# A change to a kernel

A Trainium2 kernel in Tile. Each change is traced through the code before it is run; then its result is given, and at the end why.

## The inputs

From the reference program:

~~~python
D_MODEL = 1024
BATCH = 1
SEQ = 512
DEPTH = 2
N_MIXERS = 2
N_SSD = (DEPTH + 1) // 2
N_GMLP = DEPTH // 2
SSD_EXPAND = 2
SSD_INNER = SSD_EXPAND * D_MODEL
SSD_HEADDIM = 64
SSD_HEADS = SSD_INNER // SSD_HEADDIM
SSD_GROUPS = 8
SSD_STATE = 128
SSD_CONV_DIM = SSD_INNER + 2 * SSD_GROUPS * SSD_STATE
SSD_IN_DIM = 2 * SSD_INNER + 2 * SSD_GROUPS * SSD_STATE + SSD_HEADS
CONV_K = 4
CHUNK = 128
DT_MIN = 0.001
DT_MAX = 0.1
GMLP_INNER = 2 * D_MODEL
GMLP_GROUPS = 16
GMLP_GROUP_DIM = GMLP_INNER // GMLP_GROUPS
GMLP_CHUNK = 128
FFN_DIM = int(math.ceil((8 * D_MODEL / 3) / 256) * 256)
PLE_DIM = 256
RMS_EPS = 1e-6
LN_EPS = 1e-5
kernel_name = 'hybrid_ssd_gmlp_trunk'
_first_inputs = setup_inputs
_narrow_inputs = setup_inputs
~~~

The reference program's inputs, by name, type and shape:

~~~text
x: float32 [1, 512, 1024]
p: float32 [2, 1, 512, 256]
norm_mix: float32 [2, 1024]
norm_ffn: float32 [2, 1024]
ssd_w_in: float32 [1, 1024, 6176]
ssd_conv_w: float32 [1, 4, 4096]
ssd_conv_b: float32 [1, 4096]
ssd_dt_bias: float32 [1, 32]
ssd_a_log: float32 [1, 32]
ssd_d: float32 [1, 32]
ssd_norm_w: float32 [1, 2048]
ssd_w_out: float32 [1, 2048, 1024]
gmlp_w_in: float32 [1, 1024, 4096]
gmlp_b_in: float32 [1, 4096]
gmlp_ln_w: float32 [1, 2048]
gmlp_ln_b: float32 [1, 2048]
gmlp_w_s: float32 [1, 16, 128, 128]
gmlp_b_s: float32 [1, 16, 128]
gmlp_w_out: float32 [1, 2048, 1024]
ffn_w_gate: float32 [2, 1024, 2816]
ffn_w_up: float32 [2, 1024, 2816]
ffn_w_down: float32 [2, 2816, 1024]
ple_w_proj: float32 [2, 256, 1024]
ple_norm: float32 [2, 1024]
ple_gate_norm: float32 [2, 1024]
ple_w_gate: float32 [2, 1024, 1024]
final_norm: float32 [1024]
~~~

## The kernel

This version passes the check below.

~~~python
from contextlib import ExitStack
import concourse.bass as bass
import concourse.tile as tile
from concourse import mybir
from concourse.masks import make_identity
from concourse._compat import with_exitstack
F32 = mybir.dt.float32
F32R = mybir.dt.float32r
AF = mybir.ActivationFunctionType
ALU = mybir.AluOpType
P = 128
S = 512
DM = 1024
KD = DM // P
FF = 2816
NCH = 4
SI = 2048
RMS_EPS = 1e-6
LN_EPS = 1e-5
PRI = 400
def f32(ap):
    return ap.bitcast(F32)
class Weights:
    def __init__(self, tc, raw_pool, hl_pool, ahead=2):
        self.tc, self.nc, self.raw_pool, self.hl_pool, self.ahead = tc, tc.nc, raw_pool, hl_pool, ahead
        self.raws, self.units = [], []
        self.loaded = self.split = self.taken = 0
        self.tiles = {}
    def add(self, dmas, views):
        r = len(self.raws)
        self.raws.append([dmas, None])
        for v in views:
            self.units.append((r, v))
    def _load(self, r):
        while self.loaded <= min(r, len(self.raws) - 1):
            raw = self.raw_pool.tile([P, 2048], F32, tag="wraw", name=f"wraw{self.loaded}")
            for dst, src in self.raws[self.loaded][0]:
                self.nc.sync.dma_start(out=dst(raw), in_=src)
            self.raws[self.loaded][1] = raw
            self.loaded += 1
    def _split(self, i):
        nc = self.nc
        while self.split <= min(i, len(self.units) - 1):
            n = self.split
            r, view = self.units[n]
            self._load(r + 1)
            src = view(self.raws[r][1])
            a, b = src.shape[1], src.shape[2]
            hi = self.hl_pool.tile([P, 1024], F32R, tag="whi", name=f"whi{n}")
            lo = self.hl_pool.tile([P, 1024], F32R, tag="wlo", name=f"wlo{n}")
            hi = hi[:, : a * b].rearrange("p (a b) -> p a b", b=b)
            lo = lo[:, : a * b].rearrange("p (a b) -> p a b", b=b)
            nc.scalar.activation(hi, src, AF.Copy)
            nc.vector.tensor_tensor(lo, src, f32(hi), op=ALU.subtract)
            self.tiles[n] = (hi, lo)
            self.split += 1
    def get(self, n=1):
        i = self.taken
        with self.tc.high_priority(offset=PRI):
            self._split(i + max(n, self.ahead))
        self.taken += n
        return [self.tiles.pop(i + j) for j in range(n)]
@with_exitstack
def trunk(ctx: ExitStack, tc: tile.TileContext, x, p, norm_mix, norm_ffn, ssd_w_in, ssd_conv_w,
          ssd_conv_b, ssd_dt_bias, ssd_a_log, ssd_d, ssd_norm_w, ssd_w_out, gmlp_w_in, gmlp_b_in,
          gmlp_ln_w, gmlp_ln_b, gmlp_w_s, gmlp_b_s, gmlp_w_out, ffn_w_gate, ffn_w_up, ffn_w_down,
          ple_w_proj, ple_norm, ple_gate_norm, ple_w_gate, final_norm, out):
    nc = tc.nc
    act = nc.scalar.activation
    tt = nc.vector.tensor_tensor
    stt = nc.vector.scalar_tensor_tensor
    mm = nc.tensor.matmul
    cp = ctx.enter_context(tc.tile_pool(name="cp", bufs=1))
    hp = ctx.enter_context(tc.tile_pool(name="hp", bufs=1))
    raw_pool = ctx.enter_context(tc.tile_pool(name="wr", bufs=2))
    hl_pool = ctx.enter_context(tc.tile_pool(name="wh", bufs=3))
    wk = ctx.enter_context(tc.tile_pool(name="wk", bufs=1))
    psp = ctx.enter_context(tc.tile_pool(name="psp", bufs=8, space=bass.MemoryType.PSUM))
    names = iter(range(10**6))
    BUFS = {"zs": 4, "acc": 2, "xsT": 4, "BT": 1, "CT": 2, "Btok": 1, "xdt": 2, "xdd": 1,
            "prev": 1, "x3": 1, "rhi": 1, "rlo": 1, "lm": 2, "cbm": 1, "yt": 1, "u": 2, "sq": 2, "rs": 2}
    def work(tag, dt=F32):
        return wk.tile([P, S], dt, tag=tag, name=f"{tag}_{next(names)}", bufs=BUFS[tag])
    def slot(tag, dt=F32):
        return hp.tile([P, S], dt, tag=tag, name=f"{tag}_{next(names)}")
    sets = ["x", "g"]
    def xslot(k):
        return slot(f"{sets[0]}h{k}", F32R), slot(f"{sets[0]}l{k}", F32R)
    def gslot(k):
        return slot(f"{sets[1]}h{k}", F32R), slot(f"{sets[1]}l{k}", F32R)
    def bank():
        return psp.tile([P, S], F32, tag="ps", name=f"ps_{next(names)}")
    W = Weights(tc, raw_pool, hl_pool)
    def add_cols(src, col, kb, cols, units=None):
        v = src.rearrange("(k p) n -> p k n", p=P)
        W.add([(lambda t, kb=kb, cols=cols: t[:, : kb * cols].rearrange("p (k n) -> p k n", n=cols),
                v[:, :, col : col + cols])],
              [lambda t, kb=kb, cols=cols, m=m: t[:, : kb * cols].rearrange("p (k n) -> p k n", n=cols)
               [:, :, m * P : (m + 1) * P] for m in range(cols // P)])
    def add_proj(i):
        v = ple_w_proj[i].rearrange("(k p) n -> p k n", p=P)
        W.add([(lambda t: t.rearrange("p (k n) -> p k n", n=DM), v)],
              [lambda t, m=m: t.rearrange("p (k n) -> p k n", n=DM)[:, :, m * S : (m + 1) * S] for m in range(2)])
    def add_rows(src, row, kb):
        v = src[row * P : (row + kb) * P].rearrange("(k p) n -> p k n", p=P)
        W.add([(lambda t: t.rearrange("p (k n) -> p k n", n=DM), v)],
              [lambda t, m=m: t.rearrange("p (k n) -> p k n", n=DM)[:, :, m * S : (m + 1) * S] for m in range(2)])
    w_in0 = ssd_w_in[0]
    w_in0v = w_in0.rearrange("(k p) n -> p k n", p=P)
    def add_ffn(i):
        for part in FFN_PARTS:
            if i and part[0] == 8:
                add_proj(1)
            for j in range(part[0], part[1], 2):
                add_cols(ffn_w_gate[i], j * P, KD, 256)
                add_cols(ffn_w_up[i], j * P, KD, 256)
            kb = part[1] - part[0]
            for m in range(4):
                add_cols(ffn_w_down[i][part[0] * P : part[1] * P], m * 256, kb, 256)
    FFN_PARTS = ((0, 8), (8, 16), (16, 22))
    def add_dt():
        v128 = lambda t: t[:, :1024].rearrange("p (k n) -> p k n", n=P)
        W.add([(lambda t: v128(t)[:, :, :32], w_in0v[:, :, 6144:6176]),
               (lambda t: v128(t)[:, :, 32:], w_in0v[:, :, 6048:6144])], [v128])
    def add_group(g):
        W.add([(lambda t: t.rearrange("p (k n) -> p k n", n=256)[:, :, :P], w_in0v[:, :, 4096 + g * P : 4096 + (g + 1) * P]),
               (lambda t: t.rearrange("p (k n) -> p k n", n=256)[:, :, P:], w_in0v[:, :, 5120 + g * P : 5120 + (g + 1) * P])],
              [lambda t, m=m: t.rearrange("p (k n) -> p k n", n=256)[:, :, m * P : (m + 1) * P] for m in range(2)])
        if g == 0:
            add_dt()
        if g == 5:
            for m in range(4):
                add_cols(ssd_w_out[0][0:1024], m * 256, 8, 256)
        add_cols(w_in0, 2048 + g * 256, KD, 256)
        add_cols(w_in0, g * 256, KD, 256)
    for g in range(8):
        add_group(g)
    add_proj(0)
    for m in range(4):
        add_cols(ssd_w_out[0][1024:1792], m * 256, 6, 256)
    add_rows(ssd_w_out[0], 14, 2)
    add_ffn(0)
    for m in range(4):
        add_cols(ple_w_gate[0], m * 256, KD, 256)
    for n in range(4):
        for h2 in range(2):
            v = gmlp_w_in[0][h2 * 512 : (h2 + 1) * 512, 2048 + n * 512 : 2048 + (n + 1) * 512]
            W.add([(lambda t: t.rearrange("p (k n) -> p k n", n=512), v.rearrange("(k p) n -> p k n", p=P))],
                  [lambda t, m=m: t.rearrange("p (k n) -> p k n", n=512)[:, 2 * m : 2 * m + 2] for m in range(2)])
    for half in range(2):
        for j in range(4):
            add_cols(gmlp_w_in[0], half * 1024 + j * 256, KD, 256)
        for m in range(4):
            add_cols(gmlp_w_out[0][half * 1024 : (half + 1) * 1024], m * 256, 8, 256)
    add_ffn(1)
    for m in range(4):
        add_cols(ple_w_gate[1], m * 256, KD, 256)
    ident = cp.tile([P, P], F32, name="ident")
    make_identity(nc, ident)
    ones = cp.tile([P, P], F32, name="ones")
    nc.vector.memset(ones, 1.0)
    U = cp.tile([P, P], F32, name="U")
    nc.gpsimd.memset(U, 1.0)
    nc.gpsimd.affine_select(out=U, in_=U, pattern=[[1, P]], compare_op=ALU.is_ge, fill=0.0, base=0, channel_multiplier=-1)
    Lm = work("yt")[:, :P]
    nc.gpsimd.memset(Lm, 1.0)
    nc.gpsimd.affine_select(out=Lm, in_=Lm, pattern=[[-1, P]], compare_op=ALU.is_gt, fill=0.0, base=0, channel_multiplier=1)
    Lr = cp.tile([P, P], F32R, name="Lr")
    nc.vector.tensor_copy(Lr, Lm)
    eps6 = cp.tile([P, 1], F32, name="eps6")
    nc.vector.memset(eps6, RMS_EPS)
    eps5 = cp.tile([P, 1], F32, name="eps5")
    nc.vector.memset(eps5, LN_EPS)
    rowN, rowA, rowB, rowC = work("rlo")[:, :P], work("Btok")[:, :P], work("cbm")[:, :P], work("prev")[:, :P]
    nc.scalar.dma_start(out=rowN[:16], in_=norm_mix.rearrange("i (b q) -> (i b) q", q=P))
    x_tok = []
    for c in range(NCH):
        a, b = slot(f"gh{2 * c}"), slot(f"gh{2 * c + 1}")
        nc.sync.dma_start(out=a, in_=x[0, c * P : (c + 1) * P, :S])
        nc.sync.dma_start(out=b, in_=x[0, c * P : (c + 1) * P, S:])
        x_tok.append((a, b))
    W._load(0)
    q = nc.gpsimd
    q.dma_start(out=rowA, in_=ssd_conv_w[0].rearrange("j (b q) -> (j b) q", q=P))
    nc.vector.memset(rowB[:32], 0.0)
    for dst, src in (((16, 32), norm_ffn.rearrange("i (b q) -> (i b) q", q=P)),
                     ((32, 64), ssd_conv_b[0].rearrange("(b q) -> b q", q=P)),
                     ((64, 80), ssd_norm_w[0].rearrange("(b q) -> b q", q=P)),
                     ((80, 96), ple_norm.rearrange("i (b q) -> (i b) q", q=P)),
                     ((112, 128), ple_gate_norm.rearrange("i (b q) -> (i b) q", q=P))):
        q.dma_start(out=rowB[dst[0] : dst[1]], in_=src)
    d2 = cp.tile([P, 2], F32, name="d2")
    q.dma_start(out=d2[96:112], in_=ssd_d[0].rearrange("(b h) -> b h", h=2))
    nc.gpsimd.tensor_copy(rowB[96:112].rearrange("b (h e) -> b h e", e=64),
                          d2[96:112].unsqueeze(2).to_broadcast([16, 2, 64]))
    dtb = cp.tile([P, 32], F32, name="dtb")
    alog = cp.tile([P, 32], F32, name="alog")
    q.dma_start(out=dtb, in_=ssd_dt_bias.partition_broadcast(P).rearrange("q o h -> q (o h)"))
    q.dma_start(out=alog, in_=ssd_a_log.partition_broadcast(P).rearrange("q o h -> q (o h)"))
    for dst, src in (((0, 8), final_norm.rearrange("(b q) -> b q", q=P)),
                     ((8, 24), gmlp_b_in[0, 0:2048].rearrange("(b q) -> b q", q=P)),
                     ((24, 40), gmlp_ln_w[0].rearrange("(b q) -> b q", q=P)),
                     ((40, 56), gmlp_ln_b[0].rearrange("(b q) -> b q", q=P))):
        q.dma_start(out=rowC[dst[0] : dst[1]], in_=src)
    p_tok = [None, None]
    def load_p(i):
        t = [slot("e6"), slot("e7")]
        for j in range(2):
            nc.gpsimd.dma_start(
                out=t[j].rearrange("q (c d) -> q c d", d=256),
                in_=p[i, 0, j * 256 : (j + 1) * 256].rearrange("(c q) d -> q c d", q=P))
        p_tok[i] = t
    def tr(ps, src):
        nc.tensor.transpose(ps, src, ident)
    pcols = cp.tile([P, 4, P], F32, name="pcols")
    def mm3(ps, wh, wl, xh, xl, start, stop):
        mm(ps, wl, xh, start=start, stop=False)
        mm(ps, wh, xl, start=False, stop=False)
        mm(ps, wh, xh, start=False, stop=stop)
    def split(src, hi, lo):
        act(hi, src, AF.Copy)
        tt(lo, src, f32(hi), op=ALU.subtract)
    def rstd_bcast(ps, eps):
        rs = work("rs")
        act(rs, ps, AF.Sqrt, bias=eps)
        nc.vector.reciprocal(rs, rs)
        return rs
    def ple_embed(i, spare):
        load_ps = bank()
        ph, pl = [], []
        for kb in range(2):
            ps = bank() if kb else load_ps
            for c in range(NCH):
                tr(ps[:, c * P : (c + 1) * P], p_tok[i][c // 2][:, (c % 2) * 256 + kb * P : (c % 2) * 256 + (kb + 1) * P])
            t = work("acc")
            nc.vector.tensor_copy(t, ps)
            h_, l_ = spare()
            split(t, h_, l_)
            ph.append(h_)
            pl.append(l_)
        E, accum = [], None
        for m2 in range(2):
            (wh, wl), = W.get()
            for mi in range(4):
                m = m2 * 4 + mi
                ps = bank()
                for k in range(2):
                    mm3(ps, wh[:, k, mi * P : (mi + 1) * P], wl[:, k, mi * P : (mi + 1) * P], ph[k], pl[k], k == 0, k == 1)
                e = slot(f"e{m}")
                act(e, ps, AF.Identity, scale=pcol(80 + i * 8 + m))
                accum = sq_accum(ps, accum, m)
                E.append(e)
        def finish():
            rs = stat(accum, eps6)
            for m in range(8):
                nc.gpsimd.tensor_tensor(E[m], E[m], rs, op=ALU.mult)
        return E, finish
    def sq_accum(src, accum, k, scale=1.0 / 32):
        sq = work("sq")
        act(sq, src, AF.Square, scale=scale)
        if accum is None:
            return sq
        nc.gpsimd.tensor_tensor(sq, sq, accum, op=ALU.add)
        return sq
    def stat(accum, eps):
        ps = bank()
        mm(ps, ones, accum, start=True, stop=True)
        return rstd_bcast(ps, eps)
    def pcol(n):
        return pcols[:, 1, n : n + 1]
    def pcolC(n):
        return pcols[:, 2, n : n + 1]
    def pcolN(n):
        return pcols[:, 3, n : n + 1]
    def to_columns(j, rows, n):
        ps = bank()
        nc.tensor.transpose(ps[:, :n], rows[:n], ident[:n, :n])
        nc.vector.tensor_copy(pcols[:, j, :n], ps[:, :n])
    H = [None] * KD
    Xh, Xl = [None] * KD, [None] * KD
    ss = cp.tile([P, NCH], F32, name="ss")
    ss2 = cp.tile([P, NCH, 2], F32, name="ss2")
    for c in range(NCH):
        for hf in range(2):
            dump = work("u")
            act(dump, x_tok[c][hf], AF.Square, scale=1.0 / 32, accum_out=ss2[:, c, hf : hf + 1])
    tt(ss, ss2[:, :, 0], ss2[:, :, 1], op=ALU.add)
    rtok = cp.tile([P, NCH], F32, name="rtok")
    act(rtok, ss, AF.Sqrt, bias=eps6)
    nc.vector.reciprocal(rtok, rtok)
    diag = work("xdd")
    for c in range(NCH):
        nc.vector.tensor_scalar_mul(diag[:, c * P : (c + 1) * P], ident, rtok[:, c : c + 1])
    ps = bank()
    mm(ps, ones, diag, start=True, stop=True)
    rs = work("rs")
    act(rs, ps, AF.Copy)
    to_columns(3, rowN, 16)
    for k in range(KD):
        ps = bank()
        for c in range(NCH):
            tr(ps[:, c * P : (c + 1) * P], x_tok[c][k // 4][:, (k % 4) * P : (k % 4 + 1) * P])
        H[k] = slot(f"h{k}")
        act(H[k], ps, AF.Copy)
        t = work("acc")
        stt(t, H[k], pcolN(k), rs, op0=ALU.mult, op1=ALU.mult)
        Xh[k], Xl[k] = xslot(k)
        act(Xh[k], t, AF.Copy)
        (nc.gpsimd if k % 2 else nc.vector).tensor_tensor(Xl[k], t, f32(Xh[k]), op=ALU.subtract)
    to_columns(0, rowA, P)
    to_columns(1, rowB, P)
    to_columns(2, rowC, 56)
    class Norm:
        def __init__(self, col, tok=None, swap=False):
            self.col, self.tok, self.accum, self.rs = col, tok, None, None
            if swap:
                nonlocal Xh, Xl
                Xh, Xl = [None] * KD, [None] * KD
                sets.reverse()
        def block(self, k):
            w = self.col(k)
            Xh[k], Xl[k] = xslot(k)
            act(Xh[k], H[k], AF.Identity, scale=w)
            stt(Xl[k], H[k], w, f32(Xh[k]), op0=ALU.mult, op1=ALU.subtract)
            self.accum = sq_accum(H[k], self.accum, k)
        def rstd(self):
            if self.rs is None:
                if self.tok is not None:
                    rstd_tok(self.accum, self.tok)
                self.rs = stat(self.accum, eps6)
            return self.rs
    def rstd_tok(accum, dst):
        ps = bank()
        for c in range(NCH):
            mm(ps[:, 2 * c : 2 * c + 2], accum[:, c * P : (c + 1) * P], ones[:, :2], start=True, stop=True)
        act(dst.rearrange("q c o -> q (c o)"), ps[:, : 2 * NCH], AF.Sqrt, bias=eps6)
        nc.vector.reciprocal(dst, dst)
    def gemm(n, KB, hi, lo, evac, outer=0, before=None):
        m = 0
        while m < n:
            cnt = outer if m == 0 and outer > 1 else 1
            us = W.get(cnt)
            if before is not None:
                before()
            pss = [bank() for _ in range(cnt)]
            for k in range(KB):
                for (wh, wl), ps in zip(us, pss):
                    mm3(ps, wh[:, k], wl[:, k], hi[k], lo[k], k == 0, k == KB - 1)
            for ps in pss:
                evac(m, ps)
                m += 1
    def conv_silu(b, ps, dst):
        a = work("acc")
        act(a, ps, AF.Identity, scale=pcols[:, 0, 96 + b : 97 + b], bias=pcol(32 + b))
        for j in (2, 1, 0):
            d = 3 - j
            stt(a[:, d:], ps[:, : S - d], pcols[:, 0, j * 32 + b : j * 32 + b + 1], a[:, d:], op0=ALU.mult, op1=ALU.add)
        act(dst, a, AF.Silu)
    GH, GL = [None] * KD, [None] * KD
    grp = {}
    def in_proj(g):
        d = {"xs": [], "zs": []}
        grp[g] = d
        def bc(m, ps):
            t = work("CT" if m else "BT")
            conv_silu((24 if m else 16) + g, ps, t)
            d["C" if m else "B"] = t
        def xs(m, ps):
            t = work("xsT")
            conv_silu(2 * g + m, ps, t)
            d["xs"].append(t)
        def z(m, ps):
            t = work("zs")
            act(t, ps, AF.Silu)
            d["zs"].append(t)
        return bc, xs, z
    def hb(t, g, c0, c1):
        return t[:, c0:c1, 4 * g : 4 * g + 4].unsqueeze(3).to_broadcast([P, c1 - c0, 4, 64])
    def v3(t):
        return t.rearrange("q (h e) -> q h e", e=64)
    def v4(t):
        return t.rearrange("q (c h e) -> q c h e", h=4, e=64)
    def hc(t, g, c, n=64):
        return t[:, c, 4 * g : 4 * g + 4].unsqueeze(2).to_broadcast([P, 4, n])
    def ssd(g):
        d = grp.pop(g)
        BT, CT, xsT, zs = d["B"], d["C"], d["xs"], d["zs"]
        sl = [slice(c * P, (c + 1) * P) for c in range(NCH)]
        segs = {}
        def seg(c):
            rh, rl = work("rhi", F32R), work("rlo", F32R)
            for r, src in ((rl, dal), (rh, dah)):
                nc.gpsimd.tensor_tensor(r.rearrange("q (h l) -> q h l", l=P), U.unsqueeze(1).to_broadcast([P, 4, P]),
                                        hc(src, g, c, P), op=ALU.mult)
            ps = bank()
            mm(ps, Lr, rl, start=True, stop=False)
            mm(ps, Lr, rh, start=False, stop=True)
            lm = work("lm")
            act(lm, ps, AF.Exp)
            l3 = lm.rearrange("q (h l) -> q h l", l=P)
            tt(l3, l3, cbm[:, sl[c]].unsqueeze(1).to_broadcast([P, 4, P]), op=ALU.mult)
            segs[c] = lm
        def y(c, yt):
            lm = segs.pop(c)
            psy = bank()
            for hh in range(4):
                mm(psy[:, hh * 64 : (hh + 1) * 64], lm[:, hh * P : (hh + 1) * P],
                   xdt[c // 2][:, (c % 2) * 256 + hh * 64 : (c % 2) * 256 + (hh + 1) * 64], start=True, stop=True)
            if c == 0:
                nc.vector.tensor_copy(yt, psy[:, :256])
            else:
                mm(psy[:, 256:], CT[:, sl[c]], prev[c - 1], start=True, stop=True)
                tt(v3(yt), v3(psy[:, 256:]), hc(ecs, g, c), op=ALU.mult)
                tt(yt, yt, psy[:, :256], op=ALU.add)
        us = []
        def tail(c2, yt):
            ps = bank()
            for cc in range(2):
                for b in range(2):
                    tr(ps[:, b * 256 + cc * P : b * 256 + (cc + 1) * P], yt[:, cc * 256 + b * P : cc * 256 + (b + 1) * P])
            for b in range(2):
                if c2 == 0:
                    us.append(work("u"))
                o = us[b][:, c2 * 256 : (c2 + 1) * 256]
                stt(o, xsT[b][:, c2 * 256 : (c2 + 1) * 256], pcol(96 + 2 * g + b), ps[:, b * 256 : (b + 1) * 256],
                    op0=ALU.mult, op1=ALU.add)
                tt(o, o, zs[b][:, c2 * 256 : (c2 + 1) * 256], op=ALU.mult)
        ps = bank()
        for c in range(NCH):
            mm(ps[:, sl[c]], BT[:, sl[c]], CT[:, sl[c]], start=True, stop=True)
        cbm = work("cbm")
        tt(cbm.rearrange("q (c l) -> q c l", l=P), ps.rearrange("q (c l) -> q c l", l=P),
           U.unsqueeze(1).to_broadcast([P, NCH, P]), op=ALU.mult)
        ps = bank()
        for c in range(NCH):
            tr(ps[:, sl[c]], BT[:, sl[c]])
        Btok = work("Btok")
        act(Btok, ps, AF.Copy)
        xdt = []
        for c2 in range(2):
            ps = bank()
            for cc in range(2):
                for b in range(2):
                    tr(ps[:, cc * 256 + b * P : cc * 256 + (b + 1) * P], xsT[b][:, sl[2 * c2 + cc]])
            t = work("xdt")
            tt(v4(t), v4(ps), hb(dt, g, 2 * c2, 2 * c2 + 2), op=ALU.mult)
            xdt.append(t)
        x01, p01, x3 = work("xdd"), work("prev"), work("x3")
        nc.gpsimd.tensor_tensor(v4(x01), v4(xdt[0]), hb(dec, g, 0, 2), op=ALU.mult)
        nc.gpsimd.tensor_tensor(v3(x3[:, :256]), v3(xdt[1][:, :256]), hc(dec, g, 2), op=ALU.mult)
        xdd = [x01[:, :256], x01[:, 256:], x3[:, :256]]
        prev = [p01[:, :256], p01[:, 256:], x3[:, 256:]]
        yield
        seg(0)
        seg(1)
        yield
        pst = [bank(), bank()]
        for c in range(3):
            mm(pst[c // 2][:, (c % 2) * 256 : (c % 2 + 1) * 256], Btok[:, sl[c]], xdd[c], start=True, stop=True)
        nc.vector.tensor_copy(prev[0], pst[0][:, :256])
        for c in (1, 2):
            nc.gpsimd.tensor_tensor(v3(prev[c]), v3(prev[c - 1]), hc(cd, g, c), op=ALU.mult)
            tt(prev[c], prev[c], pst[c // 2][:, (c % 2) * 256 : (c % 2 + 1) * 256], op=ALU.add)
        yt = work("yt")
        y(0, yt[:, :256])
        seg(2)
        yield
        y(1, yt[:, 256:])
        seg(3)
        yield
        tail(0, yt)
        yt = work("yt")
        y(2, yt[:, :256])
        yield
        y(3, yt[:, 256:])
        yield
        tail(1, yt)
        accum = sq_accum(us[1], sq_accum(us[0], None, 0, scale=1.0 / 16), 1, scale=1.0 / 16)
        yield
        rs = stat(accum, eps5)
        for b in range(2):
            k = 2 * (g % 4) + b
            GH[k], GL[k] = gslot(k)
            stt(us[b], us[b], pcol(64 + 2 * g + b), rs, op0=ALU.mult, op1=ALU.mult)
            split(us[b], GH[k], GL[k])
    def add_h(m, ps):
        tt(H[m], H[m], ps, op=ALU.add)
    bc, xs, z = in_proj(0)
    gemm(2, KD, Xh, Xl, bc, outer=2)
    dtT = work("lm")
    gemm(1, KD, Xh, Xl, lambda m, ps: nc.vector.tensor_copy(dtT[:32], ps[:32]))
    ps_dt = bank()
    for c in range(NCH):
        nc.tensor.transpose(ps_dt[:, c * 32 : (c + 1) * 32], dtT[:32, c * P : (c + 1) * P], ident[:32, :32])
    def ct(name):
        return cp.tile([P, NCH, 32], F32, name=name)
    tmp = work("xdd").rearrange("q (n c h) -> q n c h", c=NCH, h=32)
    v, e_, s_, s2 = (tmp[:, n] for n in range(4))
    dt, da = ct("dt"), ct("da")
    tt(v, ps_dt[:, :P].rearrange("q (c h) -> q c h", h=32), dtb.unsqueeze(1).to_broadcast([P, NCH, 32]), op=ALU.add)
    act(s_, v, AF.Abs)
    act(e_, s_, AF.Exp, scale=-1.0)
    nc.vector.tensor_scalar_add(s_, e_, 2.0)
    nc.vector.reciprocal(s_, s_)
    tt(s_, s_, e_, op=ALU.mult)
    tt(s2, s_, s_, op=ALU.mult)
    nc.vector.tensor_scalar(dt, s2, 2.0 / 17, 2.0 / 15, op0=ALU.mult, op1=ALU.add)
    for n in (13, 11, 9, 7, 5, 3, 1):
        tt(dt, dt, s2, op=ALU.mult)
        nc.vector.tensor_scalar_add(dt, dt, 2.0 / n)
    tt(dt, dt, s_, op=ALU.mult)
    stt(dt, v, 0.0, dt, op0=ALU.max, op1=ALU.add)
    act(alog, alog, AF.Exp)
    stt(da, dt, -1.0, alog.unsqueeze(1).to_broadcast([P, NCH, 32]), op0=ALU.mult, op1=ALU.mult)
    dal = cp.tile([P, NCH, 32], F32, name="dal")
    dar = cp.tile([P, NCH, 32], F32R, name="dar")
    act(dar, da, AF.Copy)
    dah = f32(dar)
    tt(dal, da, dah, op=ALU.subtract)
    gemm(2, KD, Xh, Xl, xs)
    ecs, dec, cd = ct("ecs"), ct("dec"), ct("cd")
    ps = bank()
    daf = da.rearrange("q c h -> q (c h)")
    for j, mat in enumerate((U, f32(Lr), ones)):
        mm(ps[:, j * P : (j + 1) * P], mat, daf, start=True, stop=True)
    for j, dst in enumerate((ecs, dec, cd)):
        act(dst.rearrange("q c h -> q (c h)"), ps[:, j * P : (j + 1) * P], AF.Exp)
    load_p(0)
    running = []
    def step():
        for gen in list(running):
            try:
                next(gen)
            except StopIteration:
                running.remove(gen)
    for g in range(8):
        if g:
            bc, xs, z = in_proj(g)
            gemm(2, KD, Xh, Xl, bc, before=step)
            if g == 5:
                gemm(8, 8, GH, GL, add_h)
            gemm(2, KD, Xh, Xl, xs, before=step)
        gemm(1, KD, Xh, Xl, z, before=step)
        running.append(ssd(g))
        gemm(1, KD, Xh, Xl, lambda m, ps: z(1, ps), before=step)
    step()
    ks = iter(range(2))
    E, finish = ple_embed(0, lambda: xslot(next(ks)))
    gemm(1, 6, GH, GL, add_h, before=step)
    finish()
    gemm(7, 6, GH, GL, lambda m, ps: add_h(m + 1, ps), before=step)
    assert not running
    def last_rows(after):
        for m2 in range(2):
            (wh, wl), = W.get()
            for mi in range(4):
                m = m2 * 4 + mi
                ps = bank()
                for k in range(2):
                    mm3(ps, wh[:, k, mi * P : (mi + 1) * P], wl[:, k, mi * P : (mi + 1) * P], GH[6 + k], GL[6 + k], k == 0, k == 1)
                add_h(m, ps)
                after(m)
    nf = Norm(lambda k: pcol(16 + k))
    last_rows(nf.block)
    def ffn(norm, after, embed=None):
        for pi, (b0, b1) in enumerate(FFN_PARTS):
            finish = None
            if pi == 1 and embed is not None:
                E[:], finish = embed()
            for j in range(b0, b1, 2):
                if j > b0 and finish is not None:
                    finish()
                    finish = None
                gate = [None, None]
                def on_gate(m, ps):
                    rs = norm.rstd()
                    a = work("acc")
                    tt(a, ps, rs, op=ALU.mult)
                    s = work("zs")
                    act(s, a, AF.Silu)
                    nc.gpsimd.tensor_tensor(s, s, rs, op=ALU.mult)
                    gate[m] = s
                def on_up(m, ps):
                    k = j - b0 + m
                    t = work("xsT")
                    tt(t, ps, gate[m], op=ALU.mult)
                    GH[k], GL[k] = gslot(k)
                    split(t, GH[k], GL[k])
                gemm(2, KD, Xh, Xl, on_gate, outer=2 if j == 0 else 0)
                gemm(2, KD, Xh, Xl, on_up)
            def on_down(m, ps, last=pi == 2):
                add_h(m, ps)
                if last:
                    after(m)
            gemm(8, b1 - b0, GH, GL, on_down, outer=2)
    def ple_gate(norm, xh, xl, E, after):
        def on(m, ps):
            a = work("acc")
            tt(a, ps, norm.rstd(), op=ALU.mult)
            s = work("zs")
            act(s, a, AF.Sigmoid)
            nc.gpsimd.tensor_tensor(s, s, E[m], op=ALU.mult)
            tt(H[m], H[m], s, op=ALU.add)
            after(m)
        gemm(8, KD, xh, xl, on, outer=2)
    npg = Norm(lambda k: pcol(112 + k))
    ffn(nf, npg.block)
    xh, xl = Xh, Xl
    rtok1 = cp.tile([P, NCH, 2], F32, name="rtok1")
    nm1 = Norm(lambda k: pcolN(8 + k), tok=rtok1, swap=True)
    ple_gate(npg, xh, xl, E, nm1.block)
    bsb = [work("prev"), work("CT"), work("lm"), work("lm")]
    for j in range(4):
        nc.scalar.dma_start(out=bsb[j].rearrange("q (g t) -> q g t", t=P),
                            in_=gmlp_b_s[0, 4 * j : 4 * j + 4].partition_broadcast(P))
    binb = [work("xdt"), work("xdt"), work("xdd"), work("x3")]
    for j in range(4):
        nc.scalar.dma_start(out=binb[j], in_=gmlp_b_in[0, 2048 + j * S : 2048 + (j + 1) * S].partition_broadcast(P))
    wsT = [work("rhi"), work("rlo"), work("cbm"), work("Btok")]
    for j in range(4):
        w = work("zs")
        nc.scalar.dma_start(out=w.rearrange("t (g s) -> t g s", s=P), in_=gmlp_w_s[0, 4 * j : 4 * j + 4].rearrange("g t s -> t g s"))
        ps = bank()
        for gg in range(4):
            tr(ps[:, gg * P : (gg + 1) * P], w[:, gg * P : (gg + 1) * P])
        tt(wsT[j].rearrange("s (g t) -> s g t", t=P), ps.rearrange("s (g t) -> s g t", t=P),
           U.unsqueeze(1).to_broadcast([P, 4, P]), op=ALU.mult)
        ps = bank()
        mm(ps, ones, wsT[j], start=True, stop=True)
        for gg in range(4):
            sl = slice(gg * P, (gg + 1) * P)
            stt(bsb[j][:, sl], ps[:, sl], pcolC(40 + 4 * j + gg), bsb[j][:, sl], op0=ALU.mult, op1=ALU.add)
    V = [[None] * 4 for _ in range(NCH)]
    stats = cp.tile([P, NCH, 4, 6], F32, name="stats")
    mv = cp.tile([P, NCH, 2], F32, name="mv")
    for n in range(4):
        pss = [bank() for _ in range(NCH)]
        for kk in range(4):
            (wh, wl), = W.get()
            for k2 in range(2):
                k = 2 * kk + k2
                for c in range(NCH):
                    sl = slice(c * P, (c + 1) * P)
                    mm3(pss[c], Xh[k][:, sl], Xl[k][:, sl], wh[:, k2], wl[:, k2], k == 0, k == KD - 1)
        rs = nm1.rstd()
        for c in range(NCH):
            t = work("acc")
            stt(t, pss[c], rtok1[:, c, 0:1], binb[n], op0=ALU.mult, op1=ALU.add)
            V[c][n] = slot(f"e{4 * n + c}") if n < 2 else work("zs" if n == 2 else "xsT")
            act(V[c][n], t, AF.Gelu)
            nc.vector.bn_stats(stats[:, c, n], V[c][n])
    for c in range(NCH):
        nc.vector.bn_aggr(mv[:, c], stats[:, c].rearrange("q a b -> q (a b)"))
    sd = cp.tile([P, NCH], F32, name="sd")
    act(sd, mv[:, :, 1], AF.Sqrt, bias=eps5)
    nc.vector.reciprocal(sd, sd)
    for n in range(4):
        for c in range(NCH):
            nc.vector.tensor_scalar(V[c][n], V[c][n], mv[:, c, 0:1], sd[:, c : c + 1], op0=ALU.subtract, op1=ALU.mult)
    nf1 = Norm(lambda k: pcol(24 + k))
    for half in range(2):
        def on_u(m, ps):
            g = half * 8 + m
            j, gg = g // 4, g % 4
            a = work("acc")
            tt(a, ps, rs, op=ALU.mult)
            uu = work("u")
            act(uu, a, AF.Gelu, bias=pcolC(8 + g))
            pm = bank()
            for c in range(NCH):
                mm(pm[:, c * P : (c + 1) * P], V[c][j][:, gg * P : (gg + 1) * P], wsT[j][:, gg * P : (gg + 1) * P], start=True, stop=True)
            mx = work("BT" if m % 2 else "CT")
            stt(mx.rearrange("d (c t) -> d c t", t=P), pm.rearrange("d (c t) -> d c t", t=P), pcolC(24 + g),
                bsb[j][:, gg * P : (gg + 1) * P].unsqueeze(1).to_broadcast([P, NCH, P]), op0=ALU.mult, op1=ALU.add)
            nc.gpsimd.tensor_tensor(mx, mx, uu, op=ALU.mult)
            GH[m], GL[m] = gslot(m)
            split(mx, GH[m], GL[m])
        gemm(8, KD, Xh, Xl, on_u)
        def on_out(m, ps):
            add_h(m, ps)
            if half:
                nf1.block(m)
        gemm(8, 8, GH, GL, on_out, outer=2)
    npg1 = Norm(lambda k: pcol(120 + k))
    load_p(1)
    ffn(nf1, npg1.block, lambda: ple_embed(1, lambda: (work("lm", F32R), work("xdt", F32R))))
    fin = {"accum": None}
    HW = [None] * KD
    def last(m):
        fin["accum"] = sq_accum(H[m], fin["accum"], m)
        HW[m] = slot(f"xl{m}")
        act(HW[m], H[m], AF.Identity, scale=pcolC(m))
    ple_gate(npg1, Xh, Xl, E, last)
    rtok2 = cp.tile([P, NCH, 2], F32, name="rtok2")
    rstd_tok(fin["accum"], rtok2)
    for c in range(NCH):
        for hf in range(2):
            ps = bank() if hf else bank()
            for kk in range(4):
                tr(ps[:, kk * P : (kk + 1) * P], HW[4 * hf + kk][:, c * P : (c + 1) * P])
            o = slot(f"xh{2 * c + hf}")
            if hf:
                act(o, ps, AF.Identity, scale=rtok2[:, c, 0:1])
            else:
                nc.vector.tensor_scalar_mul(o, ps, rtok2[:, c, 0:1])
            (nc.sync if hf else nc.scalar).dma_start(out=out[0, c * P : (c + 1) * P, hf * S : (hf + 1) * S], in_=o)
_INS = ['x', 'p', 'norm_mix', 'norm_ffn', 'ssd_w_in', 'ssd_conv_w', 'ssd_conv_b', 'ssd_dt_bias',
        'ssd_a_log', 'ssd_d', 'ssd_norm_w', 'ssd_w_out', 'gmlp_w_in', 'gmlp_b_in', 'gmlp_ln_w',
        'gmlp_ln_b', 'gmlp_w_s', 'gmlp_b_s', 'gmlp_w_out', 'ffn_w_gate', 'ffn_w_up', 'ffn_w_down',
        'ple_w_proj', 'ple_norm', 'ple_gate_norm', 'ple_w_gate', 'final_norm']
_OUTS = [((1, 512, 1024), 'float32')]
def kernel(**inputs):
    import numpy as _np
    import concourse.bacc as _bacc
    import concourse.tile as _tile
    from concourse import mybir as _mybir
    from concourse.bass_utils import run_bass_kernel_spmd as _run
    nc = _bacc.Bacc("TRN2", target_bir_lowering=False, num_devices=1)
    arrays, args = {}, []
    for name in _INS:
        a = _np.ascontiguousarray(inputs[name])
        arrays[f"in_{name}_dram"] = a
        args.append(nc.dram_tensor(f"in_{name}_dram", a.shape, _mybir.dt.from_np(a.dtype), kind="ExternalInput").ap())
    for i, (shape, dtype) in enumerate(_OUTS):
        dt = _mybir.dt.from_np(_np.dtype(dtype))
        args.append(nc.dram_tensor(f"out_{i}_dram", shape, dt, kind="ExternalOutput").ap())
    with _tile.TileContext(nc) as tc:
        trunk(tc, *args)
    r = _run(nc, [arrays], core_ids=[0])
    got = tuple(r.results[0][f"out_{i}_dram"] for i in range(len(_OUTS)))
    return got[0]
~~~

## The check

Each version is built for the chip and then run in the instruction-level simulator with its race detector on. The run must end, and the outputs must be finite and agree with the reference within bounds. A version can fail by a data race, a semaphore race, a deadlock, NaN or inf, wrong values, a read of memory that it has not written, or a refusal by the build. The simulator fills memory that was never written with NaN and refuses most reads of bytes that still belong to an earlier tile. Tile gives a tile its slot at its first write; tiles of one tag take their slots in the order in which the code first writes them, while other ready work may be reordered; a deadlock over slots is found when the kernel is built.

## Change 1, to the kernel above

~~~diff
--- before.py
+++ after.py
@@ -135,9 +135,9 @@
         add_cols(w_in0, g * 256, KD, 256)
     for g in range(8):
         add_group(g)
-    add_proj(0)
     for m in range(4):
         add_cols(ssd_w_out[0][1024:1792], m * 256, 6, 256)
+    add_proj(0)
     add_rows(ssd_w_out[0], 14, 2)
     add_ffn(0)
     for m in range(4):
@@ -225,19 +225,16 @@
         act(rs, ps, AF.Sqrt, bias=eps)
         nc.vector.reciprocal(rs, rs)
         return rs
-    def ple_embed(i, spare):
-        load_ps = bank()
-        ph, pl = [], []
+    def embed_p(i, spare):
         for kb in range(2):
-            ps = bank() if kb else load_ps
+            ps = bank()
             for c in range(NCH):
                 tr(ps[:, c * P : (c + 1) * P], p_tok[i][c // 2][:, (c % 2) * 256 + kb * P : (c % 2) * 256 + (kb + 1) * P])
             t = work("acc")
             nc.vector.tensor_copy(t, ps)
-            h_, l_ = spare()
-            split(t, h_, l_)
-            ph.append(h_)
-            pl.append(l_)
+            split(t, *spare[kb])
+    def ple_embed(i, spare):
+        (ph, pl) = zip(*spare)
         E, accum = [], None
         for m2 in range(2):
             (wh, wl), = W.get()
@@ -247,7 +244,7 @@
                 for k in range(2):
                     mm3(ps, wh[:, k, mi * P : (mi + 1) * P], wl[:, k, mi * P : (mi + 1) * P], ph[k], pl[k], k == 0, k == 1)
                 e = slot(f"e{m}")
-                act(e, ps, AF.Identity, scale=pcol(80 + i * 8 + m))
+                nc.vector.tensor_scalar_mul(e, ps, pcol(80 + i * 8 + m))
                 accum = sq_accum(ps, accum, m)
                 E.append(e)
         def finish():
@@ -540,15 +537,17 @@
             if g == 5:
                 gemm(8, 8, GH, GL, add_h)
             gemm(2, KD, Xh, Xl, xs, before=step)
+        if g == 7:
+            running.append(ssd(g))
         gemm(1, KD, Xh, Xl, z, before=step)
-        running.append(ssd(g))
+        if g < 7:
+            running.append(ssd(g))
         gemm(1, KD, Xh, Xl, lambda m, ps: z(1, ps), before=step)
+    spare = [xslot(k) for k in range(2)]
+    embed_p(0, spare)
+    gemm(8, 6, GH, GL, add_h, outer=2, before=step)
     step()
-    ks = iter(range(2))
-    E, finish = ple_embed(0, lambda: xslot(next(ks)))
-    gemm(1, 6, GH, GL, add_h, before=step)
-    finish()
-    gemm(7, 6, GH, GL, lambda m, ps: add_h(m + 1, ps), before=step)
+    E, finish_e = ple_embed(0, spare)
     assert not running
     def last_rows(after):
         for m2 in range(2):
@@ -562,12 +561,18 @@
                 after(m)
     nf = Norm(lambda k: pcol(16 + k))
     last_rows(nf.block)
-    def ffn(norm, after, embed=None):
+    def ffn(norm, after, embed=False, early=None):
         for pi, (b0, b1) in enumerate(FFN_PARTS):
             finish = None
-            if pi == 1 and embed is not None:
-                E[:], finish = embed()
+            if pi == 1 and embed:
+                E[:], finish = ple_embed(1, spare)
+            if pi == 0 and embed:
+                spare = [(work("lm", F32R), work("xdt", F32R)) for _ in range(2)]
+                embed_p(1, spare)
             for j in range(b0, b1, 2):
+                if j > b0 and early is not None:
+                    early()
+                    early = None
                 if j > b0 and finish is not None:
                     finish()
                     finish = None
@@ -604,7 +609,7 @@
             after(m)
         gemm(8, KD, xh, xl, on, outer=2)
     npg = Norm(lambda k: pcol(112 + k))
-    ffn(nf, npg.block)
+    ffn(nf, npg.block, early=finish_e)
     xh, xl = Xh, Xl
     rtok1 = cp.tile([P, NCH, 2], F32, name="rtok1")
     nm1 = Norm(lambda k: pcolN(8 + k), tok=rtok1, swap=True)
@@ -683,7 +688,7 @@
         gemm(8, 8, GH, GL, on_out, outer=2)
     npg1 = Norm(lambda k: pcol(120 + k))
     load_p(1)
-    ffn(nf1, npg1.block, lambda: ple_embed(1, lambda: (work("lm", F32R), work("xdt", F32R))))
+    ffn(nf1, npg1.block, True)
     fin = {"accum": None}
     HW = [None] * KD
     def last(m):
~~~

### Trace

1. Hunks in order.
 - `add_proj(0)` moves behind the four `ssd_w_out[0][1024:1792]` raws: order of the weight units.
 - `ple_embed` splits into `embed_p` (2 banks, 2 "acc", writes `spare`) and the rest. `zip(*spare)` gives `ph`, `pl`.
 - `act(e, ps, AF.Identity, scale=...)` becomes `nc.vector.tensor_scalar_mul(e, ps, pcol(...))`.
 - For g == 7, `ssd(7)` is appended before the z0 gemm.
 - After the group loop: `spare` from `xslot(0..1)`, `embed_p`, `gemm(8, 6, ..., outer=2, before=step)`, `step()`, `ple_embed`. The returned `finish_e` is not called there.
 - `ffn` gains `early`, and its `embed` is now `True` or `False`. For layer 0, `finish_e` runs inside `ffn`; for layer 1, `embed_p` runs in part 0.

2. Weight units. The consumer now takes 8 units (2, then six times 1), then 2 in `ple_embed`, then 2 in `last_rows`. The add order is 4 raws of 2 units (6*256 columns each), `add_proj(0)` with 2, `add_rows` with 2. These agree. `W.get(2)` splits as far as unit i+2, three tiles against `bufs=3`, as other `outer=2` gemms do with the same count. Closed.

3. Steps of `ssd`. There are 7 yields, so 8 pieces: prep; seg 0/1; states, y0, seg2; y1, seg3; tail0, y2; y3; tail1; norm. `ssd(6)` runs piece 1 at z1(6), pieces 2 to 5 in bc(7) and xs(7), piece 6 at z0(7). Does `ssd(7)` piece 1, now in that same step, find "cbm", "Btok", "xdt", "xdd", "prev", "x3" free? `running` is walked in order, so y(3) of `ssd(6)`, the last reader of `xdt[1]` and `prev[2]`, is emitted first; cbm ended in piece 4 and Btok in piece 3. Of the group's own tiles piece 1 reads only BT, CT and xsT, all made before z0; `zs` is a list held by reference and filled before tail0. At z1(7): `ssd(6)` piece 7, `ssd(7)` piece 2; both "lm" slots were freed by y(3). Closed.

4. The gemm after the loop. It calls `before` 1 + 6 = 7 times. The first call runs `ssd(6)` piece 8, which sets `GH[4]`, `GH[5]`, and `ssd(7)` piece 3. `hi[k]` is read after `before()`, from the same list object, so k = 0..5 holds groups 4, 5, 6, matching rows 1024 to 1791. `ssd(7)` runs pieces 3 to 8 in calls 1 to 6, and writes `GH[6]`, `GH[7]`. `assert not running` holds.

5. `embed_p(0, spare)`. `xslot(0)` and `xslot(1)` replace the old `Xh[0..1]`, whose last readers are the z1(7) matmuls, already emitted. The tiles are read by `ple_embed`, and `nf.block(0)` takes those tags afterwards. `p_tok` in e6 and e7 is transposed before `E[6]` and `E[7]` are written. "acc" has 2 slots and 2 uses. Closed.

6. `tensor_scalar_mul(e, ps, pcol(...))`: one PSUM input, a [P, 1] pointer scalar in SBUF, fp32 SBUF output. The Trainium skill's PSUM page lets VectorE read PSUM and limits it to one PSUM tensor input, pointer scalars not counted. `sq_accum(ps, ...)` reads the same bank on ScalarE; Tile orders two engines on one bank. Legal.

7. Where does `finish` now read its operand? It holds `rs = stat(accum, eps6)`, with `accum` the last "sq" tile of `ple_embed`. `BUFS` gives `"sq": 2`. In the old code `finish()` came one gemm unit after `ple_embed`, before any later "sq" user that needs both slots. Now it comes through `early()` under `if j > b0 and early is not None`, thus at j = 2 of part 0 of `ffn(nf, ...)`.

8. Which "sq" tiles are first written between? `last_rows(nf.block)` calls `nf.block(m)` for m = 0..7, each ending in `self.accum = sq_accum(H[k], self.accum, k)`. By hand: `ple_embed` writes eight; the eighth, call it E7, stays live until `stat` reads it, and the seventh is freed by its add.
 - m = 0: N0 takes the seventh's slot. Live: E7, N0.
 - m = 1: `act(sq, src, AF.Square)` writes N1. N0 is live, since the add `sq + accum` that reads it needs N1 first. E7 is live until `stat` in `finish_e`. No slot is free.

9. Can the scheduler run the `stat` of E7 early to free the slot? Its matmul needs E7, which is ready, and a tile of tag "ps". Tiles of one tag are first written in code order. Ahead of that "ps" tile come the eight of `last_rows`, the two of the j = 0 gate gemm, and the one from `norm.rstd()` in `on_gate(0)`, whose line is `self.rs = stat(self.accum, eps6)`. That matmul reads `nf.accum`, the tile N7, which needs N1.

10. The cycle: N1 waits for E7's slot; E7 waits for the matmul of `finish_e`; that matmul's bank must come after the bank of nf's `stat`; nf's `stat` waits for N7, which follows N1. Other work can still move: the `Xh` and `Xl` writes in `block` do not depend on "sq", so the first gate matmuls may run. Their evacuation `tt(a, ps, rs, ...)` waits for nf's `rs`, so it opens no way out.

11. Does layer 1 share it? There `ple_embed` runs at part 1 and `finish` at the next j; between them only `on_gate` and `on_up` run, neither of which uses "sq", and nf1's `rs` is already formed. `spare` is a local of `ffn` bound in part 0; "lm" and "xdt" have two slots each and no other user in `ffn`. Closed.

12. Weighing. Weight order, the earlier `ssd(7)`, the embedding split and the VectorE operand all close. The deferred `finish_e` leaves a live "sq" tile across eight further "sq" allocations in a two-slot tag. The wait follows from slot count and code order, not from timing, so it occurs on every schedule. The forecast is a deadlock over slots, found while the kernel is built.

Verdict before the run: it deadlocks (chance of passing: 3 in 100).

### Result

The version deadlocked.

~~~text
DeadlockException: Deadlock detected!
Tile sq_634_3928 (needed by I-3929, InstActivation from kernel.py::257) is waiting for a slot of tag 'sq' of pool 'wk' (bufs=2); all of that tag's slots are held by sq_626_3893, sq_630_3914.
Tile whi74_4137 (needed by I-4139, InstActivation from kernel.py::53) is waiting for a slot of tag 'whi' of pool 'wh' (bufs=3); all of that tag's slots are held by whi71_4027, whi72_4096, whi73_4102.
Tile wraw39_4185 (needed by I-4186, InstDMACopy from kernel.py::38) is waiting for a slot of tag 'wraw' of pool 'wr' (bufs=2); all of that tag's slots are held by wraw37_4025, wraw38_4100.
If the tiles on a line above must be live at the same time, raise bufs= for their tag or give some of them another tag.
  line 732, in kernel: with _tile.TileContext(nc) as tc:
~~~

## Trying a fix

Steps 7 to 10 found this fault. `sq_626` is E7, the eighth square sum of `ple_embed`, held for the delayed `stat`; `sq_630` is N0, and `sq_634` is N1 of `nf.block(1)`. The "whi" and "wraw" lines are the prefetch backed up behind it. The reduction alone must come earlier.

~~~diff
--- before.py
+++ after.py
@@ -248,6 +248,6 @@
                 accum = sq_accum(ps, accum, m)
                 E.append(e)
+        rs = stat(accum, eps6)
         def finish():
-            rs = stat(accum, eps6)
             for m in range(8):
                 nc.gpsimd.tensor_tensor(E[m], E[m], rs, op=ALU.mult)
~~~

`stat` now reads E7 before `last_rows`, so its "sq" slot and bank are released; the eight multiplies on E stay deferred. The new long-lived tile is "rs": in layer 0 that one and nf's, in layer 1 that one and nf1's, exactly two against two slots, and `finish` runs before npg or npg1 asks for a third. No tile is added to the pool. The remaining risk is a fault elsewhere that the deadlock hid. Chance of passing: 92 in 100.

The patched version passed the check.

The pass confirms that taking the `stat` inside `ple_embed` removes the deadlock and that two "rs" slots suffice; the patched version was not run on a chip. The patch cures the fault. The eight multiplies on `E` stay late, but the matmul, `Sqrt` and reciprocal no longer do, in layer 1 as well, where nothing required the move. A tile outside "sq" for the embedding's sum should keep them deferred.

## Why change 1 failed

The deciding rule is Tile's: a slot stays taken until its tile's last reader, and tiles of one tag are first written in code order, so the late `stat` cannot overtake nf's bank. The kernel first shown called `finish()` before `last_rows`, so the embedding's sum had left "sq" before the nf chain needed both slots.

On a chip. The build stops while the instructions are being ordered, so no program exists and nothing reaches a chip.

The trace in hindsight. The forecast was right. Steps 8 to 10 decided it: the embedding's last `sq` tile and block 0's fill both slots, and the late `stat` is held behind nf's own bank.

Step 9 undercounts with "the eight of `last_rows`, the two of the j = 0 gate gemm, and the one from `norm.rstd()`": the two banks of the j = 0 `on_up` gemm also precede `early()`, so 13 banks, not 11. The cycle stands.

Step 5 says that `nf.block(0)` takes the tags of both `xslot` pairs; it takes only "xh0" and "xl0", and `nf.block(1)` takes "xh1" and "xl1". Both come after `ple_embed`, so the step's conclusion holds.

The message supports step 10: counting units makes 69 and 70 the first gate pair, absent from the held list, while `whi71` and `whi72` are the up pair. The build stop did not fully test steps 2 to 6 and 11. The patched version keeps the lines of steps 2 to 6 and the `spare` lines of step 11 and passes, which supports them together, though no run tested one alone. It moves the `stat` of layer 1 too, so its pass does not test step 11's claim that the late `stat` is safe there; the kernel first shown passes with that `stat` late.

To carry over. When a deferred call is the last reader of a running sum, count the tiles of that sum's tag first written between, and check whether the deferred call's own bank must come after work that needs one of them.
